# A change to a kernel

A Trainium2 kernel in raw Bass. Each change is traced through the code before it is run; then its result is given, and at the end why.

## The inputs

From the reference program:

~~~python
D_MODEL = 1024
BATCH = 1
SEQ = 1024
DEPTH = 1
MIX_WIDTH = D_MODEL
ATT_WIDTH = MIX_WIDTH // 2
SGU_WIDTH = MIX_WIDTH - ATT_WIDTH
DIFF_HEADS = 4
DIFF_HEAD_DIM = ATT_WIDTH // DIFF_HEADS // 2
DIFF_VALUE_DIM = 2 * DIFF_HEAD_DIM
ROPE_DIM = DIFF_HEAD_DIM // 4
ROPE_THETA = 500000.0
QBLOCK = 128
SGU_GROUPS = 4
SGU_GROUP_WIDTH = SGU_WIDTH // SGU_GROUPS
CHUNK = 128
Q_COLS = DIFF_HEADS * 2 * DIFF_HEAD_DIM
K_COLS = DIFF_HEADS * 2 * DIFF_HEAD_DIM
V_COLS = DIFF_HEADS * DIFF_VALUE_DIM
IN_COLS = Q_COLS + K_COLS + V_COLS + 2 * SGU_WIDTH
N_GROUPS = 4
EXPERTS_PER_GROUP = 8
N_EXPERTS = N_GROUPS * EXPERTS_PER_GROUP
TOP_K_IN_GROUP = 2
D_FF_EXPERT = D_MODEL // 2
RMS_EPS = 1e-6
NEG_INF = -1e30
kernel_name = "hymba_diffattn_sgu_hmoe_layer"
~~~

The reference program's inputs, by name, type and shape:

~~~text
x: float32 [1, 1024, 1024]
positions: int32 [1, 1024]
norm_mix_g: float32 [1, 1024]
w_in: float32 [1, 1024, 2560]
q_norm_g: float32 [1, 64]
k_norm_g: float32 [1, 64]
lambda_q1: float32 [1, 64]
lambda_k1: float32 [1, 64]
lambda_q2: float32 [1, 64]
lambda_k2: float32 [1, 64]
diff_out_norm_g: float32 [1, 128]
sgu_ln_g: float32 [1, 512]
sgu_ln_b: float32 [1, 512]
sgu_w: float32 [1, 4, 128, 128]
sgu_b: float32 [1, 4, 128]
sgu_out_norm_g: float32 [1, 4, 128]
w_out: float32 [1, 1024, 1024]
norm_ffn_g: float32 [1, 1024]
router_group_w: float32 [1, 1024, 4]
router_group_b: float32 [1, 4]
router_expert_w: float32 [1, 1024, 32]
router_expert_b: float32 [1, 32]
expert_w_gate: float32 [1, 32, 1024, 512]
expert_w_up: float32 [1, 32, 1024, 512]
expert_w_down: float32 [1, 32, 512, 1024]
~~~

## The kernel

This version passes the check below. Parts that the changes do not touch are left out, as marked.

~~~python
from contextlib import ExitStack
import numpy as np
import concourse.bass as bass
from concourse import mybir
ALU = mybir.AluOpType
ACT = mybir.ActivationFunctionType
AX = mybir.AxisListType
F32 = mybir.dt.float32
F32R = mybir.dt.float32r
BF16 = mybir.dt.bfloat16
I32 = mybir.dt.int32
P = 128
BANK = 512
KB = 1024
D = 1024
SEQ = 1024
T = SEQ // P
KD = D // P
H = 4
DH = 64
QK = 2 * H
ROPE = DH // 4
HALF = ROPE // 2
THETA = 500000.0
G = 4
WB = 512
NB_IN, NB_OUT = 5, 2
EPS = 1e-6
LAMBDA_INIT = 0.2
NEG = -1e30
NG, EG = 4, 8
NE = NG * EG
F = 512
OVER = 2 * SEQ // P - 1
NT = NE + OVER + 1
NTHR = SEQ // P - 1
EMPTY = 1 << 20
SV, SU, Q, K, V = range(5)
COLUMN = {Q: 0, K: 1, V: 2, SU: 3, SV: 4}
STEPS_IN = NB_IN * KD
STEPS = STEPS_IN + NB_OUT * KD
CHUNKS = 6
AHEAD = 3
CHUNK = 3 * D * F // CHUNKS // P
RAW, RING = 8, 4
def build(nc, x, positions, norm_mix_g, w_in, q_norm_g, k_norm_g, lambda_q1, lambda_k1, lambda_q2,
          lambda_k2, diff_out_norm_g, sgu_ln_g, sgu_ln_b, sgu_w, sgu_b, sgu_out_norm_g, w_out,
          norm_ffn_g, router_group_w, router_group_b, router_expert_w, router_expert_b,
          expert_w_gate, expert_w_up, expert_w_down, out):
    ctx = ExitStack()
    with ctx:
        hn2_dram = nc.dram_tensor("hn2_rows", [SEQ, D], F32).ap()
        y_dram = nc.dram_tensor("expert_rows", [2 * SEQ, D], F32).ap()
        table_dram = nc.dram_tensor("slot_table", [P * NT, 2], I32).ap()
        base = -(-nc.sbuf_base // 64) * 64
        A = base + 31 * KB
        B = A + 64 * KB
        C = B + 80 * KB
        at_const = [base]
        def place(name, shape, dt, offset):
            return nc.alloc_sbuf_tensor_at(name, shape, dt, offset=offset)
        def const(name, shape, dt):
            size = int(np.prod(shape[1:])) * (2 if dt == BF16 else 4)
            t = place(name, shape, dt, at_const[0])
            at_const[0] += -(-size // 32) * 32
            assert at_const[0] <= A, name
            return t
        ident = const("ident", [P, P], F32)
        identb = const("identb", [P, P], BF16)
        causal = const("causal", [P, P], BF16)
        earlier = const("earlier", [P, P], BF16)
        onesb = const("onesb", [P, P], BF16)
        gmix = const("gmix", [P, D], F32)
        gffn = const("gffn", [P, D], F32)
        lng = const("lng", [P, WB], F32)
        lnb = const("lnb", [P, WB], F32)
        gsgu = const("gsgu", [P, WB], F32)
        gatt = const("gatt", [P, P], F32)
        gq = const("gq", [P, DH], F32)
        gk = const("gk", [P, DH], F32)
        lam4 = const("lam4", [P, 4, DH], F32)
        lam = const("lam", [P, 8], F32)
        wsT = const("wsT", [P, G, P], F32)
        bs = const("bs", [P, G], F32)
        router = const("router", [P, KD, NG + NE], F32)
        rbias = const("rbias", [P, NG + NE], F32)
        posi = const("posi", [P, T], I32)
        posf = const("posf", [P, T], F32)
        ang = const("ang", [P, 4, T, HALF], F32)
        cs = const("cs", [P, T, HALF], F32)
        sn = const("sn", [P, T, HALF], F32)
        ss = const("ss", [P, T], F32)
        rs = const("rs", [P, T], F32)
        ss2 = const("ss2", [P, T], F32)
        rs2 = const("rs2", [P, T], F32)
        stat = const("stat", [P, 6], F32)
        mv = const("mv", [P, T, 2], F32)
        lnr = const("lnr", [P, 2], F32)
        half = const("half", [P, QK], F32)
        sums = const("sums", [P, 2, QK], F32)
        inv = const("inv", [P, 2, QK], F32)
        sq = const("sq", [P, 2, WB], F32)
        rp = const("rp", [P, 4, QK, HALF], F32)
        nmax = const("nmax", [P, 2 * H * T], F32)
        lsum = const("lsum", [P, H * T, 2], F32)
        linv = const("linv", [P, H * T, 2], F32)
        mixc = const("mixc", [P, H * T], F32)
        hn_hi = place("hn_hi", [P, KD, SEQ], F32R, A)
        hn_lo = place("hn_lo", [P, KD, SEQ], F32R, A + 32 * KB)
        qT = place("qT", [P, H, SEQ], F32, A)
        kT = place("kT", [P, H, SEQ], F32, A + 16 * KB)
        att = place("att", [P, T, WB], F32, A + 32 * KB)
# ... lines 113 to 133 left out
        w_lo = place("w_lo", [P, RING, WB], F32R, C + 24 * KB)
        ew_raw = place("ew_raw", [P, CHUNKS, CHUNK], F32, B)
        ew_lo = place("ew_lo", [P, CHUNKS, CHUNK], F32R, B)
        ew_hi = place("ew_hi", [P, CHUNKS, CHUNK], F32R, B + CHUNKS * CHUNK * 4)
        xg = place("xg", [P, D], F32, C + 16 * KB)
        xT_hi = place("xT_hi", [P, KD, P], F32R, C + 20 * KB)
# ... lines 140 to 144 left out
        R = A + 38 * KB
        at_r = [R]
        def scratch(name, shape, dt=F32):
            size = int(np.prod(shape[1:])) * (2 if dt == BF16 else 4)
            t = place(name, shape, dt, at_r[0])
            at_r[0] += -(-size // 32) * 32
            assert at_r[0] <= A + 48 * KB, name
            return t
# ... lines 153 to 162 left out
        thr = scratch("thr", [P, NTHR])
        ocol = scratch("ocol", [P, OVER + 1])
        eid = scratch("eid", [P, OVER + 1])
        total = scratch("total", [P, T + 1, NE])
        nover = scratch("nover", [P, NE])
# ... lines 168 to 171 left out
        idx1 = scratch("idx1", [P, 1], I32)
        idx2 = scratch("idx2", [P, 1], I32)
        oh1 = scratch("oh1", [P, T, NE])
        oh2 = scratch("oh2", [P, T, NE])
# ... lines 176 to 184 left out
        cmpt = place("cmpt", [P, NE, NE], F32, A + 60 * KB)
        init = place("init", [P, 2 * NT], I32, W0 + 15 * KB)
        slots = place("slots", [P, NT, 2], I32, A + 56 * KB)
        eidi = place("eidi", [P, 2, OVER + 1], I32, A + 57 * KB)
        PS = [ctx.enter_context(nc.psum_tensor(f"ps{i}", [P, 2 * BANK], F32)) for i in range(4)]
        def bank(i):
            return PS[i // 2][:, BANK * (i % 2):BANK * (i % 2) + BANK]
        def sem(name):
            return ctx.enter_context(nc.semaphore(name))
# ... lines 194 to 219 left out
        eid_ready, rtab, init_ready, zeroed = sem("eid_ready"), sem("rtab"), sem("init_ready"), sem("zeroed")
        ew_in = [sem(f"ew_in{c}") for c in range(CHUNKS)]
        ew_hi_done, ew_lo_done = sem("ew_hi_done"), sem("ew_lo_done")
        rows_in, rows_turned, xT_hi_done, xT_lo_done = sem("rows_in"), sem("rows_turned"), sem("xT_hi_done"), sem("xT_lo_done")
        chunk_used, silu_done, hid_done, hid_turned, actT_hi_done, actT_lo_done = (
            sem(n) for n in ("chunk_used", "silu_done", "hid_done", "hid_turned", "actT_hi_done", "actT_lo_done"))
        ya_done, yb_done, y_out, idx_first, idx1_set, idx2_set, moe_done = (
            sem(n) for n in ("ya_done", "yb_done", "y_out", "idx_first", "idx1_set", "idx2_set", "moe_done"))
        yin_sem = [sem(f"yin{t}") for t in range(T)]
        h1_done, h2_done, out_done = sem("h1_done"), sem("h2_done"), sem("out_done")
# ... lines 230 to 233 left out
        def w_slice(s):
            if s < STEPS_IN:
                c = w_cols[s // KD]
                return w_in[0, (s % KD) * P:(s % KD + 1) * P, c * WB:(c + 1) * WB]
            s -= STEPS_IN
            return w_out[0, (s % KD) * P:(s % KD + 1) * P, s // KD * WB:(s // KD + 1) * WB]
        def expert_chunk(e, c):
            w = (expert_w_gate, expert_w_up, expert_w_down)[c // 2]
            rows = w.shape[2] // 2
            return w[0, bass.ds(e, 1), (c % 2) * rows:(c % 2 + 1) * rows, :].rearrange("o (k p) n -> p (o k) n", p=P)
        def by_row(ew, c):
            return ew[:, c, :].rearrange("p (k n) -> p k n", n=F if c < 4 else D)
        SMALL = [(lng[:, :], sgu_ln_g.broadcast_to([P, WB])), (lnb[:, :], sgu_ln_b.broadcast_to([P, WB])),
# ... lines 247 to 259 left out
        def done_groups(u):
            return sum(-(-(w // H + 1) // 4) for w in range(u + 1))
        block = ctx.enter_context(nc.Block())
        @block.sync
        def _(sp):
            sp.dma_start(gmix[:, :], norm_mix_g.broadcast_to([P, D])).then_inc(gmix_in, 16)
            for t in range(T):
                if t >= 4:
                    sp.wait_ge(xs_ready, t - 3)
                sp.dma_start(xin[:, t % 4, :], x_t[t]).then_inc(x_in[t % 4], 16)
            for s in range(STEPS):
                if s == RAW:
                    for dst, src in SMALL:
                        sp.dma_start(dst, src, allow_slow_non_contiguous=True).then_inc(small_in, 16)
                if s >= RAW:
                    sp.wait_ge(w_lo_done, s - RAW + 1)
                sp.dma_start(w_raw[:, s % RAW, :], w_slice(s)).then_inc(w_in_sem[s % RAW], 16)
                if s == STEPS - 1 - RING:
                    sp.wait_ge(mix_turned, 1)
                    sp.dma_start(h[:, :, :], x[0].rearrange("(t p) d -> p t d", p=P)).then_inc(hx_in, 16)
            sp.wait_ge(w_used, STEPS)
            for c in range(CHUNKS):
                sp.dma_start(by_row(ew_raw, c), expert_chunk(0, c)).then_inc(ew_in[c], 16)
            with sp.Fori(0, NE - 1) as i:
                for c in range(CHUNKS):
                    sp.wait_ge(chunk_used, CHUNKS * i + c + 1)
                    sp.dma_start(by_row(ew_raw, c), expert_chunk(i + 1, c)).then_inc(ew_in[c], 16)
            sp.wait_ge(eid_ready, 2)
            with sp.Fori(0, OVER) as o:
                e = sp.value_load(eidi[0:1, 0, bass.ds(o, 1)], min_val=0, max_val=NE)
                with sp.If(e < NE):
                    weights = sp.value_load(eidi[0:1, 1, bass.ds(o, 1)], min_val=0, max_val=NE - 1)
                    for c in range(CHUNKS):
                        sp.wait_ge(chunk_used, CHUNKS * (NE - 1) + CHUNKS * o + c + 1)
                        sp.dma_start(by_row(ew_raw, c), expert_chunk(weights, c)).then_inc(ew_in[c], 16)
            sp.wait_ge(moe_done, 1)
            for t in range(T):
                sp.dma_start(yin[:, t, :, :], y_t[t]).then_inc(yin_sem[t], 16)
            for t in range(T):
                sp.wait_ge(h2_done, t + 1)
                sp.dma_start(out_t[t], h[:, t, :]).then_inc(out_done, 16)
            sp.wait_ge(out_done, 16 * T)
        @block.gpsimd
        def _(pool):
            steps = [0]
            def link(ins):
                steps[0] += 1
                ins.then_inc(pool_step, 1)
                pool.wait_ge(pool_step, steps[0])
# ... lines 309 to 322 left out
            def rstd(dst, src, n):
                link(pool.tensor_scalar(dst, src, 1.0 / n, EPS, ALU.mult, ALU.add))
                return pool.tensor_tensor(dst, dst, half[:, 0:dst.shape[1]], ALU.pow)
# ... lines 326 to 344 left out
            def squares(n):
                m, t = normed[n]
                if m is q or m is k:
                    pool.wait_ge(acc_out, T * (Q + n // T) + t + 1)
                elif m is su:
                    pool.wait_ge(sg_gated, 2 * G if t >= T // 2 else G)
                else:
                    pool.wait_ge(o_done, H * (t + 1))
                pool.tensor_tensor(sq[:, n % 2, :], m[:, t, :], m[:, t, :], ALU.mult).then_inc(sq_done, 1)
# ... lines 354 to 365 left out
                pool.tensor_tensor(x1, rp[:, 0], rp[:, 1], ALU.subtract).then_inc(qk_done, 1)
                pool.tensor_tensor(x2, rp[:, 2], rp[:, 3], ALU.add).then_inc(qk_done, 1)
            for n, (m, t) in enumerate(normed):
                if t == 0 or m is att:
                    squares(n)
                if t + 1 < T and m is not att:
                    squares(n + 1)
                width = DH if m is q or m is k else P
                vectors = WB // width
                mt = m[:, t, :].rearrange("p (g d) -> p g d", d=width)
                r = inv[:, n % 2, 0:vectors]
                pool.wait_ge(sums_done, n + 1)
                link(rstd(r, sums[:, n % 2, 0:vectors], width))
                link(pool.tensor_tensor(mt, mt, r.unsqueeze(2).broadcast_to([P, vectors, width]), ALU.mult))
                if m is su:
                    pool.tensor_tensor(su[:, t, :], su[:, t, :], gsgu[:, :], ALU.mult).then_inc(sg_done, 1)
                    continue
                gain = (gq if m is q else gk if m is k else gatt)[:, :].unsqueeze(1).broadcast_to([P, vectors, width])
                ins = pool.tensor_tensor(mt, mt, gain, ALU.mult)
                if m is att:
                    ins.then_inc(att_done, 1)
                else:
                    link(ins)
                    rotate(mt, t)
            for t in range(T):
                pool.wait_ge(ss2_ready, t + 1)
                rstd(rs2[:, t:t + 1], ss2[:, t:t + 1], D).then_inc(rs2_ready, 1)
            pool.wait_ge(w_used, STEPS)
            pool.memset(init[:, :], EMPTY).then_inc(init_ready, 1)
            pool.wait_ge(init_ready, 1)
            pool.dma_start(table_dram.rearrange("(p a) c -> p (a c)", p=P), init[:, :]).then_inc(table_init, 16)
            pool.iota(revg[:, :], pattern=[[-1, NG]], base=NG, channel_multiplier=0,
                      allow_small_or_imprecise_dtypes=True).then_inc(rtab, 1)
            pool.iota(reve[:, :], pattern=[[-1, NE]], base=NE, channel_multiplier=0,
                      allow_small_or_imprecise_dtypes=True).then_inc(rtab, 1)
            pool.iota(ecol[:, :], pattern=[[1, NE]], base=0, channel_multiplier=0,
                      allow_small_or_imprecise_dtypes=True).then_inc(rtab, 1)
            pool.iota(thr[:, :], pattern=[[P, NTHR]], base=P, channel_multiplier=0,
                      allow_small_or_imprecise_dtypes=True).then_inc(rtab, 1)
            pool.iota(ocol[:, :], pattern=[[1, OVER + 1]], base=0, channel_multiplier=0,
                      allow_small_or_imprecise_dtypes=True).then_inc(rtab, 1)
            pool.iota(pairs[:, :, :, 0], pattern=[[0, 2], [P, T]], base=0, channel_multiplier=1).then_inc(rtab, 1)
            pool.iota(pairs[:, :, :, 1], pattern=[[SEQ, 2], [P, T]], base=0, channel_multiplier=1).then_inc(rtab, 1)
            link(pool.memset(tri[:, :, :], 1.0))
            pool.affine_select(out=tri[:, :, :], in_=tri[:, :, :], compare_op=ALU.is_ge, fill=0.0, base=0,
                               pattern=[[1, NE], [-1, NE]], channel_multiplier=0).then_inc(rtab, 1)
            pool.memset(xg[:, :], 0.0).then_inc(zeroed, 1)
            pool.wait_ge(zeroed, 1)
            pool.wait_ge(table_init, 16)
            pool.wait_ge(slots_ready, 1)
            pool.wait_ge(rtab, 8)
            for c in range(2):
                for t in range(T):
                    pool.indirect_dma_start(
                        out=table_dram, out_offset=bass.IndirectOffsetOnAxis(ap=sloti[:, c, t:t + 1], axis=0),
                        in_=pairs[:, c, t, :], in_offset=None).then_inc(table_out, 16)
            pool.wait_ge(table_out, 16 * 2 * T)
            pool.dma_start(slots[:, :, :], table_dram.rearrange("(p a) c -> p a c", p=P)).then_inc(slots_in, 16)
            pool.wait_ge(slots_in, 16)
            last_token, last_row = pool.to_reg(SEQ - 1), pool.to_reg(2 * SEQ - 1)
            def fetch_rows(i, is_set, times):
                pool.tensor_copy(idx1[:, :], slots[:, bass.ds(i, 1), 0]).then_inc(is_set, 1)
                for b in range(2):
                    pool.wait_ge(hn2_out[b], 16 * T // 2)
                pool.wait_ge(is_set, times)
                pool.indirect_dma_start(
                    out=xg[:, :], out_offset=None, in_=hn2_dram,
                    in_offset=bass.IndirectOffsetOnAxis(ap=idx1[:, 0:1], axis=0),
                    bounds_check=last_token, oob_is_err=False).then_inc(rows_in, 16)
            def tile(i):
                tiles, loads = pool.snap(i + 1), pool.snap(16 * i + 16)
                pool.wait_ge(rows_turned, tiles)
                pool.wait_ge(rows_in, loads)
                pool.tensor_copy(idx2[:, :], slots[:, bass.ds(i, 1), 1]).then_inc(idx2_set, 1)
                fetch_rows(tiles, idx1_set, tiles)
                pool.wait_ge(slots_in, 16)
                pool.wait_ge(ya_done, tiles)
                pool.wait_ge(yb_done, tiles)
                pool.wait_ge(idx2_set, tiles)
                pool.indirect_dma_start(
                    out=y_dram, out_offset=bass.IndirectOffsetOnAxis(ap=idx2[:, 0:1], axis=0),
                    in_=y[:, :], in_offset=None,
                    bounds_check=last_row, oob_is_err=False).then_inc(y_out, 16)
                pool.wait_ge(y_out, loads)
            fetch_rows(0, idx_first, 1)
            with pool.Fori(0, NE) as i:
                tile(i)
            pool.wait_ge(eid_ready, 2)
            with pool.Fori(0, OVER) as o:
                e = pool.value_load(eidi[0:1, 0, bass.ds(o, 1)], min_val=0, max_val=NE)
                with pool.If(e < NE):
                    tile(o + NE)
            pool.memset(idx2[:, :], 0).then_inc(moe_done, 1)
        @block.scalar
        def _(act):
            def copy(dst, src):
                return nc.scalar.activation(dst, src, ACT.Copy)
            def square_x(t):
                act.wait_ge(x_in[t % 4], 16 * (t // 4 + 1))
                if t:
                    act.wait_ge(ss_ready, t)
                nc.scalar.activation(sq1[:, :], xin[:, t % 4, :], ACT.Square,
                                     accum_out=ss[:, t:t + 1]).then_inc(ss_ready, 1)
            def split_w(s):
                act.wait_ge(w_in_sem[s % RAW], 16 * (s // RAW + 1))
                if s >= RING:
                    act.wait_ge(w_used, s - RING + 1)
                copy(w_hi[:, s % RING, :], w_raw[:, s % RAW, :]).then_inc(w_hi_done, 1)
            square_x(0)
            for t in range(T):
                if t + 1 < T:
                    square_x(t + 1)
                act.wait_ge(x_turned, t + 1)
                copy(hn_hi[:, :, P * t:P * t + P], PS[t % 2][:, :].rearrange("p (k n) -> p k n", n=P))\
                    .then_inc(hn_hi_done, 1)
            for s in range(RING):
                split_w(s)
            act.wait_ge(rope_arg, 2)
            nc.scalar.activation(sn[:, :, :], ang[:, 2], ACT.Sin).then_inc(sin_done, 1)
            nc.scalar.activation(cs[:, :, :], ang[:, 3], ACT.Sin).then_inc(sin_done, 1)
            act.wait_ge(lam_dot, 1)
            nc.scalar.activation(lam[:, 2:4], lam[:, 0:2], ACT.Exp).then_inc(lam_exp, 1)
            def evacuate(j):
                for t in range(T):
                    if t < T - 1:
                        act.wait_ge(acc_ready, (T - 1) * j + t + 1)
                    else:
                        act.wait_ge(w_used, KD * (j + 1))
                    dst = {SV: sv, SU: su, Q: q, K: k, V: v}[j]
                    nc.scalar.activation(dst[:, t, :], bank(t), ACT.Gelu if j in (SV, SU) else ACT.Copy)\
                        .then_inc(acc_out, 1)
            for s in range(STEPS_IN):
                if s % KD == KD - 1:
                    evacuate(s // KD)
                split_w(s + RING)
            for t in range(T):
                act.wait_ge(qk_turned, 2 * t + 1)
                copy(qT[:, :, P * t:P * t + P], bank(6).rearrange("p (h n) -> p h n", n=P)).then_inc(qT_done, 1)
            def turned_out(u, groups):
                n = u // H + 1
                for g0 in range(0, n, 4):
                    w = min(4, n - g0)
                    act.wait_ge(a_turned, groups + 1)
                    if u >= 2:
                        act.wait_ge(o_ready, u - 1)
                    copy(probT[:, u % 2, g0:g0 + w, :], bank(6)[:, 0:P * w].rearrange("p (k n) -> p k n", n=P))\
                        .then_inc(aT_done, 1)
                    groups += 1
                return groups
            groups = 0
            for u in range(H * T):
                n = u // H + 1
                for m in range(2):
                    act.wait_ge(max_done, 2 * u + m + 1)
                    if u >= 2:
                        act.wait_ge(a_turned, done_groups(u - 2))
                    nc.scalar.activation(prob[:, u % 2, m, 0:P * n], PS[(2 * u + m) % 3][:, 0:P * n], ACT.Exp,
                                         bias=nmax[:, 2 * u + m:2 * u + m + 1],
                                         accum_out=lsum[:, u, m:m + 1]).then_inc(exp_done, 1)
                if u >= 1:
                    groups = turned_out(u - 1, groups)
            groups = turned_out(H * T - 1, groups)
            for t in range(T):
                act.wait_ge(mix_turned, t + 1)
                copy(mix_hi[:, :, P * t:P * t + P], PS[t % 2][:, :].rearrange("p (k n) -> p k n", n=P))\
                    .then_inc(mix_hi_done, 1)
            for s in range(STEPS_IN + RING, STEPS):
                split_w(s)
            for t in range(T):
                act.wait_ge(h_ready, T + t + 1)
                if t:
                    act.wait_ge(ss2_ready, t)
                nc.scalar.activation(sq2[:, :], h[:, t, :], ACT.Square,
                                     accum_out=ss2[:, t:t + 1]).then_inc(ss2_ready, 1)
            for t in range(T):
                act.wait_ge(hn2_ready, t + 1)
                act.dma_start(hn2_dram[P * t:P * t + P, :], hn2[:, t % 2, :]).then_inc(hn2_out[t % 2], 16)
                act.wait_ge(h_turned, t + 1)
                if t:
                    act.wait_ge(logits, t)
                copy(hnT2[:, :, :], PS[t % 2][:, :].rearrange("p (k n) -> p k n", n=P)).then_inc(hT_done, 1)
            act.wait_ge(gd_ready, 1)
            nc.scalar.activation(gexp[:, :, :], gd[:, :, :], ACT.Exp).then_inc(gexp_done, 1)
            act.wait_ge(dm_ready, 1)
            nc.scalar.activation(r8["e2"][:, :], r8["dm"][:, :], ACT.Exp).then_inc(e2_done, 1)
            def split_chunks(i, chunks):
                for c in chunks:
                    act.wait_ge(ew_in[c], 16 * i + 16)
                    copy(ew_hi[:, c, :], ew_raw[:, c, :]).then_inc(ew_hi_done, 1)
            def turn_rows(i):
                act.wait_ge(rows_turned, i + 1)
                copy(xT_hi[:, :, :], PS[1][:, :].rearrange("p (k n) -> p k n", n=P)).then_inc(xT_hi_done, 1)
            def tile(i, ahead):
                split_chunks(i, range(AHEAD, 4))
                act.wait_ge(chunk_used, CHUNKS * i + 2)
                nc.scalar.activation(gact[:, :], bank(0), ACT.Silu).then_inc(silu_done, 1)
                split_chunks(i, range(4, CHUNKS))
                act.wait_ge(hid_turned, i + 1)
                copy(actT_hi[:, :, :], bank(4).rearrange("p (k n) -> p k n", n=P)).then_inc(actT_hi_done, 1)
                turn_rows(i + 1)
                if ahead:
                    split_chunks(i + 1, range(AHEAD - 1))
                act.wait_ge(chunk_used, CHUNKS * i + CHUNKS)
                copy(y[:, 0:BANK], bank(6)).then_inc(ya_done, 1)
                if ahead:
                    split_chunks(i + 1, range(AHEAD - 1, AHEAD))
            act.wait_ge(w_used, STEPS)
            split_chunks(0, range(AHEAD))
            turn_rows(0)
            with act.Fori(0, NE - 1) as i:
                tile(i, True)
            tile(NE - 1, False)
            act.wait_ge(eid_ready, 2)
            with act.Fori(0, OVER) as o:
                e = act.value_load(eidi[0:1, 0, bass.ds(o, 1)], min_val=0, max_val=NE)
                with act.If(e < NE):
                    split_chunks(o + NE, range(AHEAD))
                    tile(o + NE, False)
        @block.vector
        def _(dve):
            steps = [0]
            def link(ins):
                steps[0] += 1
                ins.then_inc(dve_step, 1)
                dve.wait_ge(dve_step, steps[0])
            def residual(j):
                dve.wait_ge(hx_in, 16)
                for t in range(T):
                    if t < T - 1:
                        dve.wait_ge(acc_ready, (T - 1) * (NB_IN + j) + t + 1)
                    else:
                        dve.wait_ge(w_used, STEPS_IN + KD * (j + 1))
                    dst = h[:, t, WB * j:WB * j + WB]
                    dve.tensor_tensor(dst, bank(t), dst, ALU.add).then_inc(h_ready, 1)
            def take_logits(t):
                dve.wait_ge(logits, t + 1)
                dve.tensor_tensor(lg[:, t, :], bank(4 + t % 2)[:, 0:NG + NE], rbias[:, :], ALU.add).then_inc(lg_done, 1)
            dve.wait_ge(gmix_in, 16)
            def scale_x(t):
                dve.wait_ge(rs_ready, t + 1)
                if t >= 2:
                    dve.wait_ge(x_turned, t - 1)
                dve.scalar_tensor_tensor(out=xs[:, t % 2, :], in0=xin[:, t % 4, :], scalar=rs[:, t:t + 1],
                                         in1=gmix[:, :], op0=ALU.mult, op1=ALU.mult).then_inc(xs_ready, 1)
            def lower(dst, turned, hi, t):
                return dve.tensor_tensor(dst[:, :, P * t:P * t + P],
                                         turned.rearrange("p (k n) -> p k n", n=P),
                                         hi[:, :, P * t:P * t + P].bitcast(F32), ALU.subtract)
            scale_x(0)
            for t in range(T):
                if t + 1 < T:
                    scale_x(t + 1)
                dve.wait_ge(hn_hi_done, t + 1)
                lower(hn_lo, PS[t % 2][:, :], hn_hi, t).then_inc(hn_lo_done, 1)
            def split_w(s):
                dve.wait_ge(w_hi_done, s + 1)
                dve.tensor_tensor(w_lo[:, s % RING, :], w_raw[:, s % RAW, :], w_hi[:, s % RING, :].bitcast(F32),
                                  ALU.subtract).then_inc(w_lo_done, 1)
            for s in range(RING):
                split_w(s)
            dve.wait_ge(small_in, 16 * len(SMALL))
            link(dve.tensor_copy(posf[:, :], posi[:, :]))
            for i in range(HALF):
                link(dve.tensor_scalar(ang[:, 0, :, i], posf[:, :], float(np.float32(THETA ** (-2.0 * i / ROPE))), None,
                                       ALU.mult))
            a0, turns, a2, a3 = (ang[:, i] for i in range(4))
            ROUND = 1.5 * 2.0 ** 23
            T1, T2 = 6.28125, 0.001934051513671875
            T3 = 2 * np.pi - T1 - T2
            link(dve.tensor_scalar(turns, a0, 1 / (2 * np.pi), None, ALU.mult))
            link(dve.tensor_scalar(turns, turns, ROUND, None, ALU.add))
            link(dve.tensor_scalar(turns, turns, ROUND, None, ALU.subtract))
            for c in (T1, T2, float(np.float32(T3))):
                link(dve.scalar_tensor_tensor(out=a0, in0=turns, scalar=-c, in1=a0, op0=ALU.mult, op1=ALU.add))
            LIM = 3.1415925
# ... lines 641 to 652 left out
            def layer_norm(t):
                dve.wait_ge(acc_out, T * SV + t + 1)
                if t:
                    dve.wait_ge(mv_ready, t)
                link(dve.bn_stats(stat[:, :], sv[:, t, :]))
                dve.bn_aggr(mv[:, t, :], stat[:, :]).then_inc(mv_ready, 1)
            def sum_squares(n):
                width = DH if n < 2 * T else P
                dve.wait_ge(sq_done, n + 1)
                dve.reduce_sum(sums[:, n % 2, 0:WB // width], sq[:, n % 2, :].rearrange("p (g d) -> p g d", d=width),
                               AX.X).then_inc(sums_done, 1)
# ... lines 664 to 683 left out
            def maxima(u):
                n = u // H + 1
                for m in range(2):
                    dve.wait_ge(s_ready, 2 * u + m + 1)
                    dve.tensor_reduce(nmax[:, 2 * u + m:2 * u + m + 1], PS[(2 * u + m) % 3][:, 0:P * n], AX.X, ALU.max,
                                      negate=True).then_inc(max_done, 1)
            def combine(u):
                n = u // H + 1
                dve.wait_ge(exp_done, 2 * u + 2)
                link(dve.reciprocal(linv[:, u, :], lsum[:, u, :]))
                link(dve.scalar_tensor_tensor(out=mixc[:, u:u + 1], in0=lsum[:, u, 0:1], scalar=lam[:, 5:6],
                                              in1=linv[:, u, 1:2], op0=ALU.mult, op1=ALU.mult))
                dve.scalar_tensor_tensor(out=prob[:, u % 2, 0, 0:P * n], in0=prob[:, u % 2, 1, 0:P * n],
                                         scalar=mixc[:, u:u + 1], in1=prob[:, u % 2, 0, 0:P * n],
                                         op0=ALU.mult, op1=ALU.add).then_inc(a_ready, 1)
            def head_out(u):
                t, hd = u // H, u % H
                dve.wait_ge(o_ready, u + 1)
                dve.tensor_scalar(att[:, t, P * hd:P * hd + P], bank(7)[:, 0:P], linv[:, u, 0:1], None, ALU.mult)\
                    .then_inc(o_done, 1)
# ... lines 704 to 738 left out
            def over(m, shape):
                return m.unsqueeze(2).broadcast_to(shape)
# ... lines 741 to 760 left out
                    link(dve.scalar_tensor_tensor(out=ev[:, :, :], in0=oh[:, :, :], scalar=4 * NEG, in1=ev[:, :, :],
                                                  op0=ALU.mult, op1=ALU.add))
            dve.tensor_tensor(cnt[:, :, :], oh1[:, :, :], oh2[:, :, :], ALU.add).then_inc(cnt_ready, 1)
            dve.tensor_tensor(R8["dm"], R8["m2"], R8["m1"], ALU.subtract).then_inc(dm_ready, 1)
            dve.memset(total[:, 0, :], 0.0).then_inc(dve_step, 1)
            steps[0] += 1
            dve.wait_ge(counted, 1)
            dve.wait_ge(dve_step, steps[0])
            for t in range(T):
                link(dve.tensor_tensor(total[:, t + 1, :], total[:, t, :],
                                       bank(7)[:, NE * t:NE * t + NE], ALU.add))
            link(dve.tensor_tensor(pos[:, :, :], bank(6)[:, 0:T * NE].rearrange("p (t e) -> p t e", e=NE),
                                   total[:, 0:T, :], ALU.add))
            link(dve.tensor_tensor(cmpt[:, :, 0:NTHR], total[:, T, :].unsqueeze(2).broadcast_to([P, NE, NTHR]),
                                   thr[:, :].unsqueeze(1).broadcast_to([P, NE, NTHR]), ALU.is_gt))
            link(dve.reduce_sum(nover[:, :], cmpt[:, :, 0:NTHR], AX.X))
            link(dve.tensor_tensor(cmpt[:, :, :], tri[:, :, :], nover[:, :].unsqueeze(1).broadcast_to([P, NE, NE]),
                                   ALU.mult))
            link(dve.reduce_sum(cum[:, :], cmpt[:, :, :], AX.X))
            link(dve.tensor_tensor(cmpt[:, 0:OVER + 1, :], cum[:, :].unsqueeze(1).broadcast_to([P, OVER + 1, NE]),
                                   ocol[:, :].unsqueeze(2).broadcast_to([P, OVER + 1, NE]), ALU.is_le))
            link(dve.reduce_sum(eid[:, :], cmpt[:, 0:OVER + 1, :], AX.X))
            link(dve.tensor_tensor(offs[:, :], cum[:, :], nover[:, :], ALU.subtract))
            link(dve.tensor_tensor(offs[:, :], offs[:, :], ecol[:, :], ALU.subtract))
            link(dve.tensor_scalar(offs[:, :], offs[:, :], float(NE - 1), None, ALU.add))
            link(dve.tensor_copy(posn[:, :, :], pos[:, :, :]))
            link(dve.tensor_scalar(qti[:, :, :], posn[:, :, :], 7, None, ALU.arith_shift_right))
            link(dve.tensor_copy(qt[:, :, :], qti[:, :, :]))
            link(dve.tensor_tensor(ev[:, :, :], qt[:, :, :], offs[:, :].unsqueeze(1).broadcast_to(es), ALU.add))
            link(dve.tensor_scalar(rk[:, :, :], qt[:, :, :], 0.0, None, ALU.is_gt))
            link(dve.tensor_tensor(ev[:, :, :], ev[:, :, :], rk[:, :, :], ALU.mult))
            link(dve.scalar_tensor_tensor(out=ev[:, :, :], in0=pos[:, :, :], scalar=float(NT), in1=ev[:, :, :],
                                          op0=ALU.mult, op1=ALU.add))
            link(dve.scalar_tensor_tensor(out=ev[:, :, :], in0=qt[:, :, :], scalar=float(-P * NT), in1=ev[:, :, :],
                                          op0=ALU.mult, op1=ALU.add))
            link(dve.tensor_tensor(ev[:, :, :], ev[:, :, :], ecol[:, :].unsqueeze(1).broadcast_to(es), ALU.add))
            for oh, s in ((oh1, "slot1"), (oh2, "slot2")):
                link(dve.tensor_tensor(rk[:, :, :], oh[:, :, :], ev[:, :, :], ALU.mult))
                link(dve.reduce_sum(R8[s], rk[:, :, :], AX.X))
            link(dve.tensor_copy(sloti[:, 0, :], R8["slot1"]))
            dve.tensor_copy(sloti[:, 1, :], R8["slot2"]).then_inc(slots_ready, 1)
            dve.tensor_copy(eidi[:, 0, :], eid[:, :]).then_inc(eid_ready, 1)
            dve.tensor_scalar(eidi[:, 1, :], eid[:, :], float(NE - 1), None, ALU.min).then_inc(eid_ready, 1)
            dve.wait_ge(gexp_done, 1)
            link(dve.reduce_sum(R8["gsum"], gexp[:, :, :], AX.X))
            dve.wait_ge(e2_done, 1)
            link(dve.tensor_scalar(R8["den"], R8["e2"], 1.0, None, ALU.add))
            link(dve.tensor_tensor(R8["den"], R8["den"], R8["gsum"], ALU.mult))
            link(dve.reciprocal(R8["gate1"], R8["den"]))
            link(dve.tensor_tensor(R8["gate2"], R8["gate1"], R8["e2"], ALU.mult))
            def split_chunks(i, chunks):
                for c in chunks:
                    dve.wait_ge(ew_hi_done, CHUNKS * i + c + 1)
                    dve.tensor_tensor(ew_lo[:, c, :], ew_raw[:, c, :], ew_hi[:, c, :].bitcast(F32), ALU.subtract)\
                        .then_inc(ew_lo_done, 1)
            def turn_rows(i):
                dve.wait_ge(xT_hi_done, i + 1)
                dve.tensor_tensor(xT_lo[:, :, :], PS[1][:, :].rearrange("p (k n) -> p k n", n=P),
                                  xT_hi[:, :, :].bitcast(F32), ALU.subtract).then_inc(xT_lo_done, 1)
            def tile(i, ahead):
                split_chunks(i, range(AHEAD, CHUNKS))
                dve.wait_ge(chunk_used, CHUNKS * i + 4)
                dve.wait_ge(silu_done, i + 1)
                dve.tensor_tensor(hid[:, :], bank(1), gact[:, :], ALU.mult).then_inc(hid_done, 1)
                dve.wait_ge(actT_hi_done, i + 1)
                dve.tensor_tensor(actT_lo[:, :, :], bank(4).rearrange("p (k n) -> p k n", n=P),
                                  actT_hi[:, :, :].bitcast(F32), ALU.subtract).then_inc(actT_lo_done, 1)
                turn_rows(i + 1)
                if ahead:
                    split_chunks(i + 1, range(AHEAD - 1))
                dve.wait_ge(chunk_used, CHUNKS * i + CHUNKS)
                dve.tensor_copy(y[:, BANK:], bank(7)).then_inc(yb_done, 1)
                if ahead:
                    split_chunks(i + 1, range(AHEAD - 1, AHEAD))
            split_chunks(0, range(AHEAD))
            turn_rows(0)
            with dve.Fori(0, NE - 1) as i:
                tile(i, True)
            tile(NE - 1, False)
            with dve.Fori(0, OVER) as o:
                e = dve.value_load(eidi[0:1, 0, bass.ds(o, 1)], min_val=0, max_val=NE)
                with dve.If(e < NE):
                    split_chunks(o + NE, range(AHEAD))
                    tile(o + NE, False)
            for t in range(T):
                dve.wait_ge(yin_sem[t], 16)
                dve.scalar_tensor_tensor(out=h[:, t, :], in0=yin[:, t, 0, :], scalar=r8["gate1"][:, t:t + 1],
                                         in1=h[:, t, :], op0=ALU.mult, op1=ALU.add).then_inc(h1_done, 1)
                dve.wait_ge(h1_done, t + 1)
                dve.scalar_tensor_tensor(out=h[:, t, :], in0=yin[:, t, 1, :], scalar=r8["gate2"][:, t:t + 1],
                                         in1=h[:, t, :], op0=ALU.mult, op1=ALU.add).then_inc(h2_done, 1)
        @block.tensor
        def _(pe):
            pe.wait_ge(made, 5)
            def turn(dst, src, n=KD):
                for b in range(n):
                    ins = pe.transpose(dst[:, P * b:P * b + P], src[:, P * b:P * b + P], ident[:, :])
                return ins
            for t in range(T):
                pe.wait_ge(xs_ready, t + 1)
                if t >= 2:
                    pe.wait_ge(hn_lo_done, t - 1)
                turn(PS[t % 2][:, :], xs[:, t % 2, :]).then_inc(x_turned, 1)
            pe.wait_ge(ws_masked, 1)
            for g in range(G):
                ins = pe.transpose(bank(7)[:, P * g:P * g + P], wsm[:, g, :], ident[:, :])
            ins.then_inc(ws_turned, 1)
            pe.wait_ge(hn_lo_done, T)
            def project(s, hi, lo):
                j, kk = s // KD, s % KD
                pe.wait_ge(w_lo_done, s + 1)
                for t in range(T):
                    if kk == 0 and j and j != NB_IN:
                        if j < NB_IN:
                            pe.wait_ge(acc_out, T * (j - 1) + t + 1)
                        else:
                            pe.wait_ge(h_ready, t + 1)
                    if s == 0 and t == 7:
                        pe.wait_ge(ws_out, 1)
                    rows = slice(P * t, P * t + P)
                    w = w_hi[:, s % RING, :]
                    pe.matmul(bank(t), lo[:, kk, rows], w, start=(kk == 0), stop=False)
                    pe.matmul(bank(t), hi[:, kk, rows], w_lo[:, s % RING, :], start=False, stop=False)
                    ins = pe.matmul(bank(t), hi[:, kk, rows], w, start=False, stop=(kk == KD - 1))
                    if kk == KD - 1 and t < T - 1:
                        ins.then_inc(acc_ready, 1)
                ins.then_inc(w_used, 1)
            for s in range(STEPS_IN):
                project(s, hn_hi, hn_lo)
            for t in range(T):
                pe.wait_ge(acc_out, NB_IN * T)
                pe.wait_ge(qk_done, 2 * (T + t + 1))
                if t:
                    pe.wait_ge(qT_done, t)
                turn(bank(6), q[:, t, :], H).then_inc(qk_turned, 1)
                if t:
                    pe.wait_ge(kT_done, t)
                turn(bank(7), k[:, t, :], H).then_inc(qk_turned, 1)
            pe.wait_ge(sv_done, T)
            for i in range(2 * G):
                c0, g = T // 2 * (i // G), i % G
                if i >= 6:
                    pe.wait_ge(sg_gated, i - 5)
# ... lines 904 to 923 left out
            def turn_weights(u):
                n = u // H + 1
                pe.wait_ge(a_ready, u + 1)
                for g0 in range(0, n, 4):
                    if groups[0]:
                        pe.wait_ge(aT_done, groups[0])
                    ins = turn(bank(6), prob[:, u % 2, 0, P * g0:], min(4, n - g0))
                    ins.then_inc(a_turned, 1)
                    groups[0] += 1
            def values(u):
                n, hd = u // H + 1, u % H
                if u:
                    pe.wait_ge(o_done, u)
                pe.wait_ge(aT_done, done_groups(u))
                for b in range(n):
                    ins = pe.matmul(bank(7)[:, 0:P], probT[:, u % 2, b, :], v[:, b, P * hd:P * hd + P],
                                    start=(b == 0), stop=(b == n - 1))
                ins.then_inc(o_ready, 1)
# ... lines 942 to 976 left out
            def turn_rows(i, part):
                if part == 0:
                    pe.wait_ge(rows_in, 16 * i + 16)
                cols = slice(BANK * part, BANK * part + BANK)
                ins = turn(PS[1][:, cols], xg[:, cols], KD // 2)
                if part:
                    ins.then_inc(rows_turned, 1)
            def product(dst, hi, lo, w_hi, w_lo, first, last):
                pe.matmul(dst, hi, w_hi, start=first, stop=False)
                pe.matmul(dst, hi, w_lo, start=False, stop=False)
                return pe.matmul(dst, lo, w_hi, start=False, stop=last)
            def tile(i):
                pe.wait_ge(xT_lo_done, i + 1)
                for side in range(2):
                    for kk in range(KD):
                        c, row = 2 * side + kk // (KD // 2), kk % (KD // 2)
                        if row == 0:
                            pe.wait_ge(ew_lo_done, CHUNKS * i + c + 1)
                        ins = product(bank(side), xT_hi[:, kk, :], xT_lo[:, kk, :], by_row(ew_hi, c)[:, row, :],
                                      by_row(ew_lo, c)[:, row, :], kk == 0, kk == KD - 1)
                        if row == KD // 2 - 1:
                            ins.then_inc(chunk_used, 1)
                turn_rows(i + 1, 0)
                pe.wait_ge(hid_done, i + 1)
                turn(bank(4), hid[:, :], F // P).then_inc(hid_turned, 1)
                turn_rows(i + 1, 1)
                pe.wait_ge(actT_hi_done, i + 1)
                pe.wait_ge(actT_lo_done, i + 1)
                for kk in range(F // P):
                    c, row = 4 + kk // 2, kk % 2
                    if row == 0:
                        pe.wait_ge(ew_lo_done, CHUNKS * i + c + 1)
                    for b in range(2):
                        cols = slice(BANK * b, BANK * b + BANK)
                        ins = product(bank(6 + b), actT_hi[:, kk, :], actT_lo[:, kk, :],
                                      by_row(ew_hi, c)[:, row, cols], by_row(ew_lo, c)[:, row, cols],
                                      kk == 0, kk == F // P - 1)
                    if row:
                        ins.then_inc(chunk_used, 1)
# ... lines 1016 to 1018 left out
            turn_rows(0, 1)
            with pe.Fori(0, NE) as i:
                tile(i)
            pe.wait_ge(eid_ready, 2)
            with pe.Fori(0, OVER) as o:
                e = pe.value_load(eidi[0:1, 0, bass.ds(o, 1)], min_val=0, max_val=NE)
                with pe.If(e < NE):
                    tile(o + NE)
_INS = ["x", "positions", "norm_mix_g", "w_in", "q_norm_g", "k_norm_g", "lambda_q1", "lambda_k1", "lambda_q2",
        "lambda_k2", "diff_out_norm_g", "sgu_ln_g", "sgu_ln_b", "sgu_w", "sgu_b", "sgu_out_norm_g", "w_out",
        "norm_ffn_g", "router_group_w", "router_group_b", "router_expert_w", "router_expert_b",
        "expert_w_gate", "expert_w_up", "expert_w_down"]
def kernel(**inputs):
    import numpy as _np
    import concourse.bacc as _bacc
    from concourse import mybir as _mybir
    from concourse.bass_utils import run_bass_kernel_spmd as _run
    nc = _bacc.Bacc("TRN2", target_bir_lowering=False, num_devices=1)
    arrays, args = {}, []
    for name in _INS:
        a = _np.ascontiguousarray(inputs[name])
        arrays[f"in_{name}"] = a
        args.append(nc.dram_tensor(f"in_{name}", a.shape, _mybir.dt.from_np(a.dtype), kind="ExternalInput").ap())
    args.append(nc.dram_tensor("out_0", (1, SEQ, D), F32, kind="ExternalOutput").ap())
# ... lines 1043 to 1046 left out
~~~

## The check

Each version is built for the chip and then run in the instruction-level simulator with its race detector on. The run must end, and the outputs must be finite and agree with the reference within bounds. A version can fail by a data race, a semaphore race, a deadlock, NaN or inf, wrong values, a read of memory that it has not written, or a refusal by the build. The simulator fills memory that was never written with NaN and refuses most reads of bytes that still belong to an earlier tile.

## Change 1, to the kernel above

~~~diff
--- before.py
+++ after.py
@@ -32,7 +32,7 @@
 NE = NG * EG
 F = 512
 OVER = 2 * SEQ // P - 1
-NT = NE + OVER + 1
+NT = NE + OVER + 2
 NTHR = SEQ // P - 1
 EMPTY = 1 << 20
 SV, SU, Q, K, V = range(5)
@@ -40,7 +40,7 @@
 STEPS_IN = NB_IN * KD
 STEPS = STEPS_IN + NB_OUT * KD
 CHUNKS = 6
-AHEAD = 3
+AHEAD = 4
 CHUNK = 3 * D * F // CHUNKS // P
 RAW, RING = 8, 4
 def build(nc, x, positions, norm_mix_g, w_in, q_norm_g, k_norm_g, lambda_q1, lambda_k1, lambda_q2,
@@ -432,29 +432,32 @@
                     out=xg[:, :], out_offset=None, in_=hn2_dram,
                     in_offset=bass.IndirectOffsetOnAxis(ap=idx1[:, 0:1], axis=0),
                     bounds_check=last_token, oob_is_err=False).then_inc(rows_in, 16)
-            def tile(i):
-                tiles, loads = pool.snap(i + 1), pool.snap(16 * i + 16)
-                pool.wait_ge(rows_turned, tiles)
-                pool.wait_ge(rows_in, loads)
-                pool.tensor_copy(idx2[:, :], slots[:, bass.ds(i, 1), 1]).then_inc(idx2_set, 1)
-                fetch_rows(tiles, idx1_set, tiles)
+            def tile(n):
+                pool.wait_ge(rows_turned, n + 1)
+                pool.tensor_copy(idx2[:, :], slots[:, bass.ds(n - 1, 1), 1]).then_inc(idx2_set, 1)
+                fetch_rows(n + 1, idx1_set, n)
                 pool.wait_ge(slots_in, 16)
-                pool.wait_ge(ya_done, tiles)
-                pool.wait_ge(yb_done, tiles)
-                pool.wait_ge(idx2_set, tiles)
+                pool.wait_ge(ya_done, n)
+                pool.wait_ge(yb_done, n)
+                pool.wait_ge(idx2_set, n)
                 pool.indirect_dma_start(
                     out=y_dram, out_offset=bass.IndirectOffsetOnAxis(ap=idx2[:, 0:1], axis=0),
                     in_=y[:, :], in_offset=None,
                     bounds_check=last_row, oob_is_err=False).then_inc(y_out, 16)
-                pool.wait_ge(y_out, loads)
+                pool.wait_ge(rows_in, 16 * n + 32)
+                pool.wait_ge(y_out, 16 * n)
             fetch_rows(0, idx_first, 1)
-            with pool.Fori(0, NE) as i:
-                tile(i)
+            pool.wait_ge(rows_turned, 1)
+            pool.wait_ge(rows_in, 16)
+            fetch_rows(1, idx_first, 2)
+            pool.wait_ge(rows_in, 32)
+            with pool.Fori(1, NE + 1) as n:
+                tile(n)
             pool.wait_ge(eid_ready, 2)
-            with pool.Fori(0, OVER) as o:
-                e = pool.value_load(eidi[0:1, 0, bass.ds(o, 1)], min_val=0, max_val=NE)
+            with pool.Fori(NE + 1, NE + 1 + OVER) as n:
+                e = pool.value_load(eidi[0:1, 0, bass.ds(n - (NE + 1), 1)], min_val=0, max_val=NE)
                 with pool.If(e < NE):
-                    tile(o + NE)
+                    tile(n)
             pool.memset(idx2[:, :], 0).then_inc(moe_done, 1)
         @block.scalar
         def _(act):
@@ -556,19 +559,18 @@
                 act.wait_ge(rows_turned, i + 1)
                 copy(xT_hi[:, :, :], PS[1][:, :].rearrange("p (k n) -> p k n", n=P)).then_inc(xT_hi_done, 1)
             def tile(i, ahead):
-                split_chunks(i, range(AHEAD, 4))
                 act.wait_ge(chunk_used, CHUNKS * i + 2)
                 nc.scalar.activation(gact[:, :], bank(0), ACT.Silu).then_inc(silu_done, 1)
-                split_chunks(i, range(4, CHUNKS))
+                split_chunks(i, range(AHEAD, CHUNKS))
                 act.wait_ge(hid_turned, i + 1)
                 copy(actT_hi[:, :, :], bank(4).rearrange("p (k n) -> p k n", n=P)).then_inc(actT_hi_done, 1)
                 turn_rows(i + 1)
                 if ahead:
-                    split_chunks(i + 1, range(AHEAD - 1))
+                    split_chunks(i + 1, range(AHEAD // 2))
                 act.wait_ge(chunk_used, CHUNKS * i + CHUNKS)
                 copy(y[:, 0:BANK], bank(6)).then_inc(ya_done, 1)
                 if ahead:
-                    split_chunks(i + 1, range(AHEAD - 1, AHEAD))
+                    split_chunks(i + 1, range(AHEAD // 2, AHEAD))
             act.wait_ge(w_used, STEPS)
             split_chunks(0, range(AHEAD))
             turn_rows(0)
@@ -827,11 +829,11 @@
                                   actT_hi[:, :, :].bitcast(F32), ALU.subtract).then_inc(actT_lo_done, 1)
                 turn_rows(i + 1)
                 if ahead:
-                    split_chunks(i + 1, range(AHEAD - 1))
+                    split_chunks(i + 1, range(AHEAD // 2))
                 dve.wait_ge(chunk_used, CHUNKS * i + CHUNKS)
                 dve.tensor_copy(y[:, BANK:], bank(7)).then_inc(yb_done, 1)
                 if ahead:
-                    split_chunks(i + 1, range(AHEAD - 1, AHEAD))
+                    split_chunks(i + 1, range(AHEAD // 2, AHEAD))
             split_chunks(0, range(AHEAD))
             turn_rows(0)
             with dve.Fori(0, NE - 1) as i:
~~~

### Trace

1. The hunks in order.
 - `NT` goes from 48 to 49 (OVER = 15). It touches `table_dram`, `init`, `slots` and the slot arithmetic.
 - `AHEAD` goes from 3 to 4. It touches `ew_hi`, `ew_lo`, `ew_in`, `ew_hi_done`, `ew_lo_done`.
 - Pool: `tile(n)` counts from 1 and waits for `rows_turned` n+1. It fetches rows n+1 into `xg`, scatters `y` of tile n-1, then waits on `rows_in` and `y_out`. A second fetch stands before the loop, and the loop bounds shift.
 - Scalar: the leading `split_chunks(i, range(AHEAD, 4))` goes; the look-ahead is cut at `AHEAD // 2`.
 - Vector: the same cut.

2. Sizes and slot values. `init` is [P, 98] I32, 392 bytes at `W0 + 15 * KB`, against 384 before. `slots` is 392 bytes at A+56 KB, and `eidi` starts at A+57 KB, so it clears. What lies after `init` is among the left-out lines, but growth is 8 bytes. The slot is pos*49 - qt*128*49 + column, below 128*49 = 6272, and the intermediate pos*49 stays near 50,000. The Trainium skill's VectorE page gives exactness below 2^24, so this holds.

3. Largest `slots` index. The last overflow trip has n = NE + OVER = 47 and calls `fetch_rows(48, ...)`. With NT = 49 the last index is 48. The main loop ends at n = 32 and fetches 33. `slots[:, bass.ds(n - 1, 1), 1]` starts at 0. `eidi` is indexed by n - 33, from 0 to 14. All are in bounds. A never-filled slot holds EMPTY, which `bounds_check` with `oob_is_err=False` skips, leaving `xg` initialised.

4. Chunk order with AHEAD = 4. Before the loop both Scalar and Vector split chunks 0..3 of tile 0. In tile 0 Scalar waits `chunk_used` 2, which PE reaches with chunks 0 and 1. Scalar then splits 4 and 5, giving `ew_hi_done` 5 and 6. Vector starts with chunks 4 and 5, waiting for those. Does this make a cycle? PE needs only chunks 0..3 for `chunk_used` 4, and those are already split. Vector then gets `silu_done` and `chunk_used` 4 and makes `hid`. No cycle.

5. Look-ahead for tile 1. Scalar splits chunks 0, 1 before `chunk_used` 6 and 2, 3 after it. Each waits `ew_in[c]` 32, whose load waited for `chunk_used` c+1 of tile 0, so PE has finished with `ew_hi` of that chunk. Counts: tile 0 leaves `ew_hi_done` at 6, and chunks 0..3 of tile 1 make 7..10, matching `CHUNKS * i + c + 1`. Tile 30 prepares 0..3 for tile 31, which runs with `ahead` false and splits 4, 5. An overflow tile splits 0..3, then 4, 5. Both engines agree.

6. Could Scalar overwrite `gact` early, now that its leading split is gone? For tile i+1 it waits `chunk_used` 6i+8. PE starts tile i+1 after `xT_lo_done` i+2, which Vector increments after its `hid` multiply and its wait on `actT_hi_done`. So the old `gact` has been read. Closed.

7. Pool's fetches. Fetch 0, then `rows_turned` 1 and `rows_in` 16, fetch 1, `rows_in` 32. At n = 1: `rows_turned` 2 (PE has turned rows 1 in its tile 0), fetch 2, later `rows_in` 48. At n = 17: fetch 18, `rows_in` 304 = 16*19. At n = 32: fetch 33, `rows_in` 544 = 16*34. Every fetch is waited for before `idx1` is rewritten, and `xg` is rewritten only after PE has turned it. `idx_first` 2 and `idx1_set` n match their increments. `idx2` is rewritten only after `y_out` 16(n-1). These close.

8. Deadlock of the new loop. PE tile i waits `rows_in` 16i+32, satisfied by fetch i+1. That fetch is issued at n = i (or in the prologue for i = 0), after `rows_turned` i+1, made by PE tile i-1. It needs nothing of tile i, so no cycle.

9. Who holds off the next write of `y`? Writers are Scalar, `copy(y[:, 0:BANK], bank(6)).then_inc(ya_done, 1)`, and Vector, `dve.tensor_copy(y[:, BANK:], bank(7)).then_inc(yb_done, 1)`. The reader is Pool's scatter with `in_=y[:, :]`. It is one buffer with no index by tile. Neither writer waits on `y_out`; both wait `chunk_used` 6i+6.

10. In the old order, `y_out` 16 ended Pool's tile 0, and the next trip then issued fetch 2. PE tile 1 runs `turn_rows(2, 0)`, which waits `rows_in` 48, before its down products. So the writes of `y` for tile 1 followed scatter 0 through `rows_in`. That was the only protection.

11. In the new order at n = 1: `fetch_rows(2, ...)` is issued first, then the waits `ya_done` 1 and `yb_done` 1, then scatter 0 reading `y`, then `rows_in` 48 and `y_out` 16. The `rows_in` count 48 no longer depends on scatter 0.

12. Is there another path? In tile 1 PE waits `xT_lo_done` 2, `ew_lo_done` 7..12, `rows_in` 48, `hid_done` 2, `actT_hi_done` 2 and `actT_lo_done` 2. Chunks come from SP, which waits `chunk_used`. Scalar waits `ew_in`, `chunk_used`, `hid_turned`, `rows_turned`; Vector waits `ew_hi_done`, `chunk_used`, `silu_done`, `actT_hi_done`, `xT_hi_done`. None comes from Pool after scatter 0. Fetch 3, which does follow `y_out` 16, is needed only by PE tile 2. So Scalar's and Vector's writes of `y` for tile 1 are unordered with scatter 0's reads.

13. Could queue order help? Fetch 2 is issued before scatter 0, so its completion says nothing about the scatter. The Trainium skill's DMA page says the ordering available is the completion semaphore, here `y_out`, and only Pool waits on it. The real time between them is most of a tile, so values may well come out right, but nothing orders the accesses.

14. The last scatter is still covered by `y_out` 16*n before `moe_done`, so the final loads are ordered. The fault is confined to reuse of `y` from tile 1 on.

15. Weighing: counts, indices, chunk splits and progress all close. Moving the next fetch ahead of the scatter removed the single chain that guarded `y`. The missing order holds on every trip, first between scatter 0 and the tile 1 copies into `y`. The forecast is a data race on SBUF `y` reported by the detector.

Verdict before the run: it fails with a data race (chance of passing: 5 in 100).

### Result

The version failed with a data race.

~~~text
RaceCondition: Single-core race (core 0)
WRITE(y_122) without proper synchronization with prior op READ(y_122) that updates y_out to 16, but this WRITE only waited on y_out >= 0. The prior op is SDMA packets on SWDGE queue 0 (qPoolDynamic) engines 0,1,2,3,4,5,6,7,8,9,10,11,12,13,14,15 (#21 on engine 0).
Prior Instruction I-1253 :  PL DMACopy wait:S[idx2_set]>=R[Pool_Pool___fori_1219_i_snap_1222] out=[dt.float32@expert_rows_set:[[1024, 2048], [1, 1024]]] in=[dt.float32@y_122_set:[[1024, 128], [1, 1024]], dt.int32@idx2_159_set:[[1, 128], [1, 1]], R[Pool_val_2047_1204]] queue=qPoolDynamic mode=Copy oob_is_err=False cce_op=AluOpType.bypass single_packet=False ant_dge_precooked=False  update:S[y_out]+=16
Current Instruction I-3159 : DVE TensorCopy wait:S[chunk_used]>=R[DVE_tmp_3131] out=[dt.float32@y_122_set+512:[[1024, 128], [1, 512]]] in=[dt.float32@ps3_set+512:[[1024, 128], [1, 512]]]  update:S[yb_done]++1
~~~

## Trying a fix

Steps 9 to 12 found it. The prior op is Pool's scatter reading `y`, raising `y_out` to 16; the current one is Vector's copy of `bank(7)`, waiting only on `chunk_used`, hence `y_out` >= 0. Both writers of `y` need a `y_out` wait; putting the scatter first would undo the change.

~~~diff
--- before.py
+++ after.py
@@ -569,4 +569,5 @@
                     split_chunks(i + 1, range(AHEAD // 2))
                 act.wait_ge(chunk_used, CHUNKS * i + CHUNKS)
+                act.wait_ge(y_out, 16 * i)
                 copy(y[:, 0:BANK], bank(6)).then_inc(ya_done, 1)
                 if ahead:
@@ -832,4 +833,5 @@
                     split_chunks(i + 1, range(AHEAD // 2))
                 dve.wait_ge(chunk_used, CHUNKS * i + CHUNKS)
+                dve.wait_ge(y_out, 16 * i)
                 dve.tensor_copy(y[:, BANK:], bank(7)).then_inc(yb_done, 1)
                 if ahead:
~~~

Tile i writes `y` only after `y_out` 16*i, the completion of scatter i-1. That scatter needs `ya_done` and `yb_done` i and `rows_turned` i+1, all made by earlier tiles, so no cycle forms. Scatter i raises the count only after both writers have passed their waits, so no semaphore race follows. Tile 0 waits for 0. The remaining risk is a second fault hidden behind the first, since the run stopped early. Chance of passing: 91 in 100.

The patched version passed the check.

The run confirms that with both waits the version passes; it was not run on a chip. The patch cures the fault: each half of `y` is rewritten only once the previous tile's scatter has completed. The early fetch stays. Given up is only the overlap of one tile's writes of `y` with the previous scatter's reads, which a single buffer cannot allow. Neither line was tested without the other.

## Why change 1 failed

The rule: a reused buffer may be rewritten by another engine only after something ordered behind its earlier reader's completion. Before the change, `pool.wait_ge(y_out, loads)` ended a trip ahead of the next fetch, and PE's wait for that fetch carried the order to both writers.

A chip could be harmed too: the Trainium skill's DMA page says only the full completion semaphore shows that a DMA has finished, so a slow scatter could send tile 1's values to tile 0's rows (not run).

The trace in hindsight. The forecast before the run was right. Steps 10 to 12 decided it, and they hold. Recounted values agree: `rows_in` 304 at n = 17 and 544 at n = 32, last slot index 48, `ew_lo_done` 7 to 12 for tile 1, 392 bytes for `init`. Step 2 left open what follows `init`, which is among the left-out lines. Step 13's guess that values may come out right is not tested by this result. The patched version changes only the two `y` writers, which settles the doubts on chunk split, slot table and progress as far as the check goes.

To carry over. When a prefetch is moved ahead of the store that used to precede it, check whether the prefetch's semaphore was also the only thing telling other engines that the store had finished reading its single buffer.
